# A change to a kernel

A Trainium2 kernel in Tile. Each change is traced through the code before it is run; then its result is given, and at the end why.

## The inputs

From the reference program:

~~~python
D_MODEL = 1024
BATCH = 1
SEQ = 256
DEPTH = 2
CHUNK = 64
N_MIXERS = 3
ALPHA = (2.0 * DEPTH) ** 0.25
BETA = (8.0 * DEPTH) ** -0.25
LN_EPS = 1e-5
RMS_EPS = 1e-6
SC_WIDTH = 3
MLA_HEADS = 8
QK_NOPE = 128
QK_ROPE = 64
V_HEAD = 128
Q_LORA = 3 * D_MODEL // 8
KV_LORA = D_MODEL // 4
ROPE_THETA = 10000.0
Q_BLOCK = 128
CONF_WIDTH = 31
D_FF = 4 * D_MODEL
N_A = len(range(0, DEPTH, N_MIXERS))
N_B = len(range(1, DEPTH, N_MIXERS))
N_C = len(range(2, DEPTH, N_MIXERS))
N_A_LAYERS = DEPTH // 2
N_B_LAYERS = DEPTH - N_A_LAYERS
EPS = 1e-6
D_RNN = D_MODEL
RG_HEADS = 4
RG_BLOCK = D_RNN // RG_HEADS
CONV_W = 4
RG_C = 8.0
HEAD_DIM = 128
N_HEADS = D_MODEL // HEAD_DIM
D_ATT = N_HEADS * HEAD_DIM
MOBA_BLOCK = 256
MOBA_TOPK = 3
Q_CHUNK = 16
NEG_INF = -1e30
_drawn_inputs = setup_inputs
def setup_inputs(seed=0):
    out = dict(first_inputs(seed))
    for name, value in second_inputs(seed + 1).items():
        if name != "x":
            out[name + "_2"] = value
    return out
def setup_inputs(seed=0):
    import zlib
    import numpy as np
    out = dict(_drawn_inputs(seed))
    spreads = {}
    factors = {'mla_g_q': 8.0,
     'mla_g_kv': 8.0,
     'mla_w_uk': 2.856,
     'norm_g_2': 8.0,
     'rg_conv_b_2': 7.553,
     'rg_b_a_2': 8.0,
     'rg_b_x_2': 8.0,
     'kv_norm_g_2': 8.0,
     'kv_mod_b_2': 8.0,
     'final_norm_g_2': 2.82}
    for name, (base, spread) in spreads.items():
        noise = np.random.default_rng([zlib.crc32(name.encode()), seed]).standard_normal(out[name].shape)
        drawn = base * np.exp(spread * noise) if base else spread * noise
        out[name] = jnp.asarray(drawn.astype(out[name].dtype))
    for name, factor in factors.items():
        out[name] = (out[name] * factor).astype(out[name].dtype)
    return out
~~~

## The kernel

This version passes the check below.

~~~python
import math
from contextlib import ExitStack
import concourse.bass as bass
import concourse.tile as tile
from concourse import mybir
from concourse.masks import make_identity
F32 = mybir.dt.float32
F32R = mybir.dt.float32r
BF16 = mybir.dt.bfloat16
AF = mybir.ActivationFunctionType
ALU = mybir.AluOpType
AX = mybir.AxisListType
PSUM = bass.MemoryType.PSUM
DRAM = bass.MemoryType.DRAM
P = 128
D = 1024
SEQ = 256
NF = 16
ALPHA = 4.0 ** 0.25
LN_EPS = 1e-5
RMS_EPS = 1e-6
MLA_SCALE = 192.0 ** -0.5
ATT_SCALE = 128.0 ** -0.5
RAW = 3
RING = 4
R_MIX, R_FF, R_NORM, R_KVN, R_FIN, R_MLA, R_MODB = 0, 4, 8, 10, 11, 12, 13
V_SH0, V_SC0, V_G0, V_KSH, V_KSC, V_SH1, V_SC1, V_G1 = range(8)
MOD_NORM = {V_SC0: R_NORM, V_KSC: R_KVN, V_SC1: R_NORM + 1}
def block_kernel(ctx, tc, d, out):
    nc = tc.nc
    PE, ACT, DVE, POOL = nc.tensor, nc.scalar, nc.vector, nc.gpsimd
    per = ctx.enter_context(tc.tile_pool(name="per", bufs=1))
    ring = ctx.enter_context(tc.tile_pool(name="ring", bufs=RING))
    psa = ctx.enter_context(tc.tile_pool(name="psa", bufs=4, space=PSUM))
    psm = ctx.enter_context(tc.tile_pool(name="psm", bufs=4, space=PSUM))
    drp = ctx.enter_context(tc.tile_pool(name="drp", bufs=1, space=DRAM))
    def bank(shape):
        return psm.tile(shape, F32, name="mm", tag="mm")
    entries = []
    index = {}
    def add(name, ap):
        index[name] = len([e for e in entries if e[0] == "w"])
        entries.append(("w", ap, name))
    def add_mod(v, q):
        entries.append(("m", d["mods"][v, q], (v, q)))
    mods = [(v, q) for v in range(8) for q in range(4)]
    def add_ff(layer):
        mine = mods[16 * layer:16 * layer + 16]
        for j in range(NF):
            add(f"f1_{layer}_{j}", d["ffa"][layer, j])
            if j >= 2:
                add(f"f2_{layer}_{j - 2}", d["ffb"][layer, j - 2])
                add_mod(*mine.pop(0))
                if j in (5, 9):
                    add_mod(*mine.pop(0))
        add(f"f2_{layer}_{NF - 2}", d["ffb"][layer, NF - 2])
        add(f"f2_{layer}_{NF - 1}", d["ffb"][layer, NF - 1])
    for p in range(4):
        for i, s in enumerate("chb"):
            if s == "b" and p in (1, 2):
                add(f"so{p - 1}", d["sc_out"][p - 1])
            add(f"s{s}{p}", d["sc_in"][3 * p + i])
    add("so2", d["sc_out"][2])
    add("so3", d["sc_out"][3])
    add_ff(0)
    add("mC", d["mla_c"])
    add("mA0", d["mla_a"][0])
    add("mA1", d["mla_a"][1])
    add("mP0", d["mla_p"][0])
    add("mQ", d["mla_q"])
    for p in range(1, 4):
        add(f"mP{p}", d["mla_p"][p])
        if p >= 2:
            add(f"mO{p - 2}", d["mla_o"][p - 2])
    add("mO2", d["mla_o"][2])
    add("mO3", d["mla_o"][3])
    add_ff(1)
    add("ru0", d["rg_in"][0])
    add("rg0", d["rg_in"][4])
    for h in range(1, 4):
        add(f"ru{h}", d["rg_in"][h])
        add(f"rx{h - 1}", d["rg_gate"][h - 1])
        if h >= 2:
            add(f"ro{h - 2}", d["rg_out"][h - 2])
        add(f"rg{h}", d["rg_in"][4 + h])
    add("rx3", d["rg_gate"][3])
    add("ro2", d["rg_out"][2])
    add("ro3", d["rg_out"][3])
    for p in range(4):
        for s, src, o in (("v", "w_kv", 4), ("k", "w_kv", 0), ("q", "att_in", 0), ("g", "att_in", 4)):
            add(f"a{s}{p}", d[src][o + p])
        if p:
            add(f"ao{p - 1}", d["att_out"][p - 1])
    add("ao3", d["att_out"][3])
    st = dict(dma=0, prep=0, wprep=0, freed=0)
    raws, ready = {}, {}
    freed_names = set()
    order = [e[2] for e in entries if e[0] == "w"]
    pend = []
    accs = {}
    def issue_dma(parts=1):
        i = st["dma"]
        if i >= len(entries):
            return
        st["dma"] += 1
        ap = entries[i][1]
        w = ap.shape[1]
        t = ring.tile([P, 2048], F32, name="raw", tag="raw", bufs=RAW)
        for k in range(parts):
            s = slice(k * w // parts, (k + 1) * w // parts)
            nc.sync.dma_start(t[:, s], ap[:, s])
        raws[i] = t
    def pieces(w):
        if w <= 1024:
            return [(0, w)]
        return [(0, w // 2), (w // 2, w)]
    def split(hi, lo, src):
        ACT.activation(hi, src, AF.Copy)
        DVE.tensor_tensor(lo, src, hi.bitcast(F32), ALU.subtract)
    def process():
        i = st["prep"]
        kind, ap, info = entries[i]
        w = ap.shape[1]
        if kind == "w":
            n = st["wprep"]
            if n >= RING and order[n - RING] not in freed_names:
                return None
            hi = ring.tile([P, 2048], F32R, name="whi", tag="whi")
            lo = ring.tile([P, 2048], F32R, name="wlo", tag="wlo")
            t = raws.pop(i)
            ps = pieces(w) if n > 0 else [(k * w // 4, (k + 1) * w // 4) for k in range(4)]
            for a, b in ps:
                split(hi[:, a:b], lo[:, a:b], t[:, a:b])
            ready[info] = (hi, lo)
            st["wprep"] += 1
        else:
            mod_part(raws.pop(i), *info)
        st["prep"] += 1
        issue_dma()
        return kind
    def pump(n=1):
        while n > 0 and st["prep"] < len(entries):
            k = process()
            if k is None:
                return
            if k == "w":
                n -= 1
        flush_mods()
    def get(name):
        while name not in ready:
            if process() is None:
                raise RuntimeError(f"{name} is used before a slot of the ring is free: {list(ready)}")
        return ready[name]
    def use(name, kt):
        hi, lo = get(name)
        w = entries_w[name]
        return (hi[:, :w].rearrange("p (k c) -> p k c", k=kt), lo[:, :w].rearrange("p (k c) -> p k c", k=kt))
    entries_w = {e[2]: e[1].shape[1] for e in entries if e[0] == "w"}
    def free(*names):
        for n in names:
            ready.pop(n)
            freed_names.add(n)
    x = [per.tile([P, D], F32, name=f"x{t}") for t in range(2)]
    a0 = [per.tile([P, 8, SEQ], F32R, name=f"a0{s}") for s in "hl"]
    cols = per.tile([P, 8, 12], F32, name="cols")
    ident = per.tile([P, P], F32, name="ident")
    identb = per.tile([P, P], BF16, name="identb")
    masks = per.tile([P, 2, P], BF16, name="masks")
    ones = per.tile([P, P], F32R, name="ones")
    cs = per.tile([P, 8], F32, name="cs")
    sp4 = per.tile([P, 8], F32, name="sp4")
    mhalf = per.tile([P, 1], F32, name="mhalf")
    POOL.memset(mhalf, -0.5)
    scratch = drp.tile([8, D], F32, name="scratch")
    def small(n=1):
        return per.tile([P, n], F32, name=f"small{n}", tag=f"small{n}", bufs=12)
    rowt = {}
    def load_row(key, src):
        t = per.tile([P, D], F32, name="row", tag="row", bufs=5)
        POOL.dma_start(t, src.partition_broadcast(P))
        rowt[key] = t
    def const_row(r):
        load_row(("c", r), d["rows"][r])
    def mod_row(v):
        load_row(("v", v), scratch[v])
    def mm_ws(ps, W, mov, nk):
        for n in range(2):
            c = slice(n * P, n * P + P)
            for k in range(nk):
                wh, wl = W[0][:, k, c], W[1][:, k, c]
                PE.matmul(ps[:, n, :], wh, mov[0][:, k, :], start=k == 0, stop=False)
                PE.matmul(ps[:, n, :], wh, mov[1][:, k, :], start=False, stop=False)
                PE.matmul(ps[:, n, :], wl, mov[0][:, k, :], start=False, stop=k == nk - 1)
    def mm_as(ps, W, sta, t, nk, k0=0, start=True, stop=True):
        s = slice(t * P, t * P + P)
        for k in range(nk):
            f, e = start and k == 0, stop and k == nk - 1
            ah, al = sta[0][:, k0 + k, s], sta[1][:, k0 + k, s]
            PE.matmul(ps, ah, W[0][:, k, :], start=f, stop=False)
            PE.matmul(ps, ah, W[1][:, k, :], start=False, stop=False)
            PE.matmul(ps, al, W[0][:, k, :], start=False, stop=e)
    def new_acc():
        return [[psa.tile([P, 512], F32, name="acc", tag="acc") for n in range(2)] for t in range(2)]
    def mm_out(acc, t, name, src, first, last):
        W = use(name, 2)
        s = slice(t * P, t * P + P)
        for k in range(2):
            f, e = first and k == 0, last and k == 1
            ah, al = src[0][:, k, s], src[1][:, k, s]
            for n in range(2):
                c = slice(n * 512, n * 512 + 512)
                PE.matmul(acc[t][n], ah, W[0][:, k, c], start=f, stop=False)
                PE.matmul(acc[t][n], ah, W[1][:, k, c], start=False, stop=False)
            for n in range(2):
                c = slice(n * 512, n * 512 + 512)
                PE.matmul(acc[t][n], al, W[0][:, k, c], start=False, stop=e)
    def transposed(src, dst, t, n):
        ps = bank([P, 4, P])
        for i in range(4):
            PE.transpose(ps[:, i, :], src[:, i * P:(i + 1) * P], ident)
        s = slice(t * P, t * P + P)
        split(dst[0][:, 4 * n:4 * n + 4, s], dst[1][:, 4 * n:4 * n + 4, s], ps)
    def ln_a(t, acc, g, b):
        sta = per.tile([P, 2, 6], F32, name="bnst", tag="bnst", bufs=2)
        mv, rs = small(2), small()
        for n in range(2):
            s = slice(n * 512, n * 512 + 512)
            DVE.scalar_tensor_tensor(x[t][:, s], x[t][:, s], ALPHA, acc[t][n], ALU.mult, ALU.add)
            DVE.bn_stats(sta[:, n, :], x[t][:, s])
        DVE.bn_aggr(mv, sta)
        POOL.tensor_scalar(rs, mv[:, 1:2], LN_EPS, None, ALU.add)
        POOL.tensor_tensor(rs, rs, mhalf, ALU.pow)
        for n in range(2):
            s = slice(n * 512, n * 512 + 512)
            DVE.scalar_tensor_tensor(x[t][:, s], x[t][:, s], mv[:, 0:1], g[:, s], ALU.subtract, ALU.mult)
        for n in range(2):
            s = slice(n * 512, n * 512 + 512)
            DVE.scalar_tensor_tensor(x[t][:, s], x[t][:, s], rs, b[:, s], ALU.mult, ALU.add)
    def ln_b(t, dst):
        for n in range(2):
            transposed(x[t][:, n * 512:n * 512 + 512], dst, t, n)
    def rstd_of(ss, n):
        ms, rs = small(), small()
        DVE.tensor_scalar(ms, ss[:, 0:1], 1.0 / n, RMS_EPS, ALU.mult, ALU.add)
        if ss.shape[1] == 2:
            DVE.scalar_tensor_tensor(ms, ss[:, 1:2], 1.0 / n, ms, ALU.mult, ALU.add)
        POOL.tensor_tensor(rs, ms, mhalf, ALU.pow)
        return rs
    def rms_x(t, wf):
        ss = small(2)
        for n in range(2):
            junk = wf()
            ACT.activation(junk, x[t][:, n * 512:n * 512 + 512], AF.Square, accum_out=ss[:, n:n + 1])
        return rstd_of(ss, D)
    def modulated(t, rs, G, B, wf):
        hs = []
        for n in range(2):
            s = slice(n * 512, n * 512 + 512)
            h = wf()
            DVE.scalar_tensor_tensor(h, x[t][:, s], rs, G[:, s], ALU.mult, ALU.mult)
            DVE.tensor_tensor(h, h, B[:, s], ALU.add)
            hs.append(h)
        return hs
    def mod_part(raw, v, q):
        if q == 0:
            accs[v] = ff_env["acc"]()
        acc = accs[v]
        for i in range(2):
            k = 2 * q + i
            w = raw[:, i * D:(i + 1) * D]
            if k == 0:
                DVE.tensor_scalar(acc, w, cs[:, 0:1], None, ALU.mult)
            else:
                DVE.scalar_tensor_tensor(acc, w, cs[:, k:k + 1], acc, ALU.mult, ALU.add)
        if q == 3:
            pend.append([0, v, None])
    ff_env = {}
    def flush_mods():
        for e in list(pend):
            age, v, hl = e
            env = ff_env
            if age == 0:
                acc = accs.pop(v)
                e[2] = []
                for n in range(2):
                    hi, lo = env["mh"](), env["ml"]()
                    split(hi, lo, acc[:, n * 512:n * 512 + 512])
                    bt = env["wf"]()
                    nc.sync.dma_start(bt[0:1, :], d["rows"][R_MODB + v:R_MODB + v + 1, n * 512:n * 512 + 512])
                    gt = None
                    if v in MOD_NORM:
                        gt = env["wf"]()
                        r = MOD_NORM[v]
                        nc.sync.dma_start(gt[0:1, :], d["rows"][r:r + 1, n * 512:n * 512 + 512])
                    e[2].append((hi, lo, bt, gt))
            elif age == 2:
                for n in range(2):
                    hi, lo, bt, gt = hl[n]
                    ps = bank([P, 512])
                    PE.matmul(ps, ones, hi, start=True, stop=False)
                    PE.matmul(ps, ones, lo, start=False, stop=True)
                    DVE.tensor_tensor(bt[0:1, :], bt[0:1, :], ps[0:1, :], ALU.add)
                    if gt is not None:
                        DVE.scalar_tensor_tensor(bt[0:1, :], bt[0:1, :], 1.0, gt[0:1, :], ALU.add, ALU.mult)
                    nc.sync.dma_start(scratch[v:v + 1, n * 512:n * 512 + 512], bt[0:1, :])
                pend.remove(e)
            e[0] += 1
    nc.scalar.dma_start(cols, d["cols"])
    with tc.tile_pool(name="start", bufs=1) as sp:
        xT = sp.tile([P, 8, SEQ], F32, name="xT")
        i0 = entries[0][1]
        t0 = ring.tile([P, 2048], F32, name="raw", tag="raw", bufs=RAW)
        for k in range(4):
            nc.scalar.dma_start(xT[:, 2 * k:2 * k + 2, :], d["xT"][:, 2 * k:2 * k + 2, :])
            nc.sync.dma_start(t0[:, 512 * k:512 * k + 512], i0[:, 512 * k:512 * k + 512])
        raws[0] = t0
        st["dma"] = 1
        for _ in range(RAW - 1):
            issue_dma()
        make_identity(nc, ident)
        whi = ring.tile([P, 2048], F32R, name="whi", tag="whi")
        wlo = ring.tile([P, 2048], F32R, name="wlo", tag="wlo")
        for k in range(4):
            s = slice(2 * k, 2 * k + 2)
            split(a0[0][:, s, :], a0[1][:, s, :], xT[:, s, :])
            c = slice(512 * k, 512 * k + 512)
            split(whi[:, c], wlo[:, c], t0[:, c])
    ready[order[0]] = (whi, wlo)
    raws.pop(0)
    st["prep"] = 1
    st["wprep"] = 1
    issue_dma()
    pump(RING - 1)
    for t in range(2):
        nc.scalar.dma_start(x[t], d["x"][t])
    DVE.tensor_copy(identb, ident)
    of = per.tile([P, P], F32, name="of")
    POOL.memset(of, 1.0)
    DVE.tensor_copy(ones, of)
    maskf = per.tile([P, 2, P], F32, name="maskf")
    nc.scalar.dma_start(maskf, d["masks"])
    DVE.tensor_copy(masks, maskf)
    for r in range(4):
        const_row(R_MIX + r if r < 2 else R_FF + r - 2)
    tiny = ctx.enter_context(tc.tile_pool(name="tiny", bufs=1))
    ACT.activation(cs, cols[:, :, 11], AF.Sigmoid)
    DVE.tensor_tensor(cs, cs, cols[:, :, 11], ALU.mult)
    lam = cols[:, :, 10]
    e_, z_, q_, s_, m_ = (tiny.tile([P, 8], F32, name=f"tiny{i}") for i in range(5))
    DVE.scalar_tensor_tensor(z_, lam, -1.0, lam, ALU.mult, ALU.min)
    POOL.memset(e_, math.e)
    POOL.tensor_tensor(e_, e_, z_, ALU.pow)
    DVE.tensor_scalar(z_, e_, 2.0, None, ALU.add)
    DVE.reciprocal(z_, z_)
    DVE.tensor_tensor(z_, z_, e_, ALU.mult)
    DVE.tensor_tensor(q_, z_, z_, ALU.mult)
    DVE.memset(s_, 1.0 / 19)
    for n in range(17, 0, -2):
        DVE.tensor_tensor(s_, s_, q_, ALU.mult)
        DVE.tensor_scalar(s_, s_, 1.0 / n, None, ALU.add)
    DVE.tensor_tensor(s_, s_, z_, ALU.mult)
    DVE.tensor_scalar(m_, lam, -1.0, 0.0, ALU.mult, ALU.max)
    DVE.scalar_tensor_tensor(sp4, s_, 2.0, m_, ALU.mult, ALU.add)
    DVE.tensor_scalar(sp4, sp4, 4.0, None, ALU.mult)
    def phase(es, nwf, **tags):
        pool = es.enter_context(tc.tile_pool(name="ph", bufs=1))
        def wf(shape=(P, 512)):
            return pool.tile(list(shape), F32, name="wf", tag="wf", bufs=nwf)
        def mk(tag, bufs):
            def f():
                return pool.tile([P, 512], F32R, name=tag, tag=tag, bufs=bufs)
            return f
        return pool, wf, {k: mk(k, b) for k, b in tags.items()}
    def hl(f):
        return [f["oh"](), f["ol"]()]
    def v3(t):
        return t.rearrange("p (a b) -> p a b", a=2)
    def pair(f, h, l):
        return [v3(f[h]()), v3(f[l]())]
    def finish(acc, names, srcs, first, after0):
        for i in range(2):
            mm_out(acc, 0, names[i], srcs[i], first and i == 0, i == 1)
        after0()
        for i in range(2):
            mm_out(acc, 1, names[i], srcs[i], first and i == 0, i == 1)
        free(*names)
    def hybrid_t(names, movs, t, wf):
        ps = bank([P, 512])
        for i, nm in enumerate(names):
            mm_as(ps[:, 256 * i:256 * i + 256], use(nm, 8), movs[i], t, 8)
        s = wf()
        ACT.activation(s, ps, AF.Copy)
        return s
    def hybrid_T(ss):
        out_ = []
        for i in range(2):
            ps = bank([P, 2, SEQ])
            for t in range(2):
                for n in range(2):
                    PE.transpose(ps[:, n, t * P:(t + 1) * P], ss[t][:, 256 * i + n * P:256 * i + n * P + P], ident)
            out_.append(ps)
        return out_
    def feed_forward(layer, acc_prev, env, ln_rows, start_ln):
        wf, f = env["wf"], env["f"]
        def relu2(ps):
            r, h = wf(), wf()
            hh = pair(f, "oh", "ol")
            ACT.activation(r, ps.rearrange("p a b -> p (a b)"), AF.Relu)
            DVE.tensor_tensor(h, r, r, ALU.mult)
            ACT.activation(hh[0].rearrange("p a b -> p (a b)"), r, AF.Square)
            DVE.tensor_tensor(hh[1].rearrange("p a b -> p (a b)"), h,
                              hh[0].rearrange("p a b -> p (a b)").bitcast(F32), ALU.subtract)
            return hh
        nm = [f"f1_{layer}_0", f"f1_{layer}_1"]
        start_ln(0)
        s0 = hybrid_t(nm, [a0, a0], 0, wf)
        start_ln(1)
        s1 = hybrid_t(nm, [a0, a0], 1, wf)
        free(*nm)
        pump(2)
        hid = {}
        acc = None
        for j in range(2, NF):
            ps = bank([P, 2, SEQ])
            mm_ws(ps, use(f"f1_{layer}_{j}", 8), a0, 8)
            free(f"f1_{layer}_{j}")
            if j == 2:
                pT = hybrid_T([s0, s1])
                hid[0] = relu2(pT[0])
                hid[1] = relu2(pT[1])
            hid[j] = relu2(ps)
            pump()
            if acc is None:
                acc = new_acc()
            nm2 = f"f2_{layer}_{j - 2}"
            for t in range(2):
                mm_out(acc, t, nm2, hid[j - 2], j == 2, False)
            del hid[j - 2]
            free(nm2)
            pump()
        return acc, [f"f2_{layer}_{NF - 2}", f"f2_{layer}_{NF - 1}"], [hid[NF - 2], hid[NF - 1]]
    def scores(qT, kT, mask, pe=None):
        banks = []
        for hh in range(2):
            ps = bank([P, 2, SEQ])
            for t in range(2):
                s = slice(t * P, t * P + P)
                o = ps[:, t, :]
                ql, qh = qT[1][:, hh, s], qT[0][:, hh, s]
                PE.matmul(o, qh, kT[0][:, hh, :], start=True, stop=False)
                PE.matmul(o, qh, kT[1][:, hh, :], start=False, stop=False)
                PE.matmul(o, ql, kT[0][:, hh, :], start=False, stop=False)
                if pe is not None:
                    qp, kp, pr = pe
                    r = slice(hh * 64, hh * 64 + 64)
                    PE.matmul(o, qp[0][r, pr, s], kp[0][r, :], start=False, stop=False)
                    PE.matmul(o, qp[0][r, pr, s], kp[1][r, :], start=False, stop=False)
                    PE.matmul(o, qp[1][r, pr, s], kp[0][r, :], start=False, stop=False)
                PE.matmul(o[:, s], identb, mask, start=False, stop=True)
            banks.append(ps)
        return banks
    def softmax(banks, scale, wf):
        res = []
        for hh in range(2):
            mx, nm, sm, rc = small(2), small(2), small(2), small(2)
            ps = banks[hh]
            for t in range(2):
                DVE.reduce_max(mx[:, t:t + 1], ps[:, t, :P * (t + 1)], axis=AX.X)
            DVE.tensor_scalar(nm, mx, -scale, None, ALU.mult)
            p = wf()
            for t in range(2):
                ACT.activation(p[:, P * t:P * t + P * (t + 1)], ps[:, t, :P * (t + 1)], AF.Exp,
                               bias=nm[:, t:t + 1], scale=scale, accum_out=sm[:, t:t + 1])
            res.append((p, sm, rc))
        for p, sm, rc in res:
            DVE.reciprocal(rc, sm)
            for t in range(2):
                s = slice(P * t, P * t + P * (t + 1))
                DVE.tensor_scalar(p[:, s], p[:, s], rc[:, t:t + 1], None, ALU.mult)
        return [r[0] for r in res]
    def attend(ps_, pts, vt):
        for hh in range(2):
            p = ps_[hh]
            pb = bank([P, 3, P])
            for i, c in enumerate((256, 0, 128)):
                PE.transpose(pb[:, i, :], p[:, c:c + P], ident)
            split(pts[hh][0][:, 1:4, :], pts[hh][1][:, 1:4, :], pb)
        o = bank([P, 2, SEQ])
        for hh in range(2):
            c = slice(hh * P, hh * P + P)
            for k in range(2):
                m = slice(2 - 2 * k, 4 - 2 * k)
                vh, vl = vt[0][:, k, c], vt[1][:, k, c]
                PE.matmul(o[:, hh, :], vh, pts[hh][0][:, m, :], start=k == 0, stop=False)
                PE.matmul(o[:, hh, :], vh, pts[hh][1][:, m, :], start=False, stop=False)
                PE.matmul(o[:, hh, :], vl, pts[hh][0][:, m, :], start=False, stop=k == 1)
        return o
    def prob_tiles(pool):
        pts = []
        for hh in range(2):
            pr = [pool.tile([P, 4, P], F32R, name=f"pt{hh}{s}") for s in "hl"]
            for t in pr:
                DVE.tensor_copy(t[:, 0, :], zero)
            pts.append(pr)
        return pts
    zero = per.tile([P, P], F32, name="zero")
    POOL.memset(zero, 0.0)
    es = ExitStack()
    pool, wf, f = phase(es, 10, oh=3, ol=3, mh=2, ml=2)
    ff_env.update(wf=wf, f=f, mh=f["mh"], ml=f["ml"],
                  acc=lambda: pool.tile([P, D], F32, name="macc", tag="macc", bufs=2))
    chp = [pool.tile([P, 2, SEQ + 2], F32, name=f"chp{i}") for i in range(2)]
    for t in chp:
        POOL.memset(t, 0.0)
    gs = {}
    acc = new_acc()
    for p in range(4):
        pc = bank([P, 2, SEQ])
        mm_ws(pc, use(f"sc{p}", 8), a0, 8)
        free(f"sc{p}")
        c_sb = wf()
        ACT.activation(c_sb, pc.rearrange("p a b -> p (a b)"), AF.Copy)
        pump()
        ph = bank([P, 2, SEQ])
        mm_ws(ph, use(f"sh{p}", 8), a0, 8)
        free(f"sh{p}")
        ch = chp[p % 2]
        DVE.tensor_tensor(ch[:, :, 2:], v3(c_sb), ph, ALU.mult)
        cv = v3(wf())
        for i in range(2):
            j = 2 * p + i
            DVE.tensor_scalar(cv[:, i, :], ch[:, i, 2:258], cols[:, j, 2:3], None, ALU.mult)
            DVE.scalar_tensor_tensor(cv[:, i, :], ch[:, i, 1:257], cols[:, j, 1:2], cv[:, i, :], ALU.mult, ALU.add)
            DVE.scalar_tensor_tensor(cv[:, i, :], ch[:, i, 0:256], cols[:, j, 0:1], cv[:, i, :], ALU.mult, ALU.add)
        pump()
        if p in (1, 2):
            for t in range(2):
                mm_out(acc, t, f"so{p - 1}", gs[p - 1], p == 1, False)
            free(f"so{p - 1}")
            pump()
        pb = bank([P, 2, SEQ])
        mm_ws(pb, use(f"sb{p}", 8), a0, 8)
        free(f"sb{p}")
        g = v3(wf())
        DVE.tensor_tensor(g, cv, pb, ALU.mult)
        gs[p] = pair(f, "oh", "ol")
        split(gs[p][0], gs[p][1], g)
        pump()
    def lnrows(base, i):
        return rowt[("c", base + 2 * i)], rowt[("c", base + 2 * i + 1)]
    def ln_start(acc, g, b):
        def run(t):
            if t == 0:
                ln_b(0, a0)
                ln_a(1, acc, g, b)
            else:
                ln_b(1, a0)
        return run
    g, b = lnrows(R_MIX, 0)
    finish(acc, ["so2", "so3"], [gs[2], gs[3]], False, lambda: ln_a(0, acc, g, b))
    acc2, names, srcs = feed_forward(0, acc, ff_env, None, ln_start(acc, g, b))
    const_row(R_MIX + 2)
    const_row(R_MIX + 3)
    g2, b2 = lnrows(R_FF, 0)
    finish(acc2, names, srcs, False, lambda: ln_a(0, acc2, g2, b2))
    while pend:
        flush_mods()
    ln_b(0, a0)
    pump(1)
    ln_a(1, acc2, g2, b2)
    es.close()
    es = ExitStack()
    pool, wf, f = phase(es, 8, qh=1, ql=1, kh=1, kl=1, vh=2, vl=2, oh=2, ol=2)
    a1 = [pool.tile([P, 8, SEQ], F32R, name=f"a1{s}") for s in "hl"]
    rope = pool.tile([P, 2, 2, 64], F32, name="rope")
    nc.sync.dma_start(rope, d["rope"])
    gq = pool.tile([P, 640], F32, name="gq")
    POOL.dma_start(gq, d["rows"][R_MLA, 0:640].partition_broadcast(P))
    pts = prob_tiles(pool)
    def down_c(t):
        pc = bank([P, 256])
        mm_as(pc, use("mC", 8), a0, t, 8)
        return pc
    def down_a(t):
        pa = bank([P, 448])
        mm_as(pa, use("mA0", 4), a0, t, 4, 0, True, False)
        mm_as(pa, use("mA1", 4), a0, t, 4, 4, False, True)
        return pa
    def norm_c(t, pc):
        ss, n = small(), wf()
        ACT.activation(n[:, :256], pc, AF.Square, accum_out=ss)
        rs = rstd_of(ss, 256)
        DVE.scalar_tensor_tensor(n[:, :256], pc, rs, gq[:, 384:640], ALU.mult, ALU.mult)
        return n
    def norm_a(t, pa):
        ss, n, m = small(), wf(), wf()
        ACT.activation(n[:, :384], pa[:, :384], AF.Square, accum_out=ss)
        rs = rstd_of(ss, 384)
        kp = pa[:, 384:448]
        C, S = rope[:, t, 0, :], rope[:, t, 1, :]
        DVE.tensor_tensor(m[:, 0:64], kp, C, ALU.mult)
        DVE.tensor_tensor(m[:, 64:96], kp[:, 32:64], S[:, 0:32], ALU.mult)
        DVE.tensor_tensor(m[:, 96:128], kp[:, 0:32], S[:, 32:64], ALU.mult)
        for i in range(2):
            DVE.tensor_tensor(n[:, 384 + 64 * i:448 + 64 * i], m[:, 0:64], m[:, 64:128], ALU.add)
        DVE.scalar_tensor_tensor(n[:, :384], pa[:, :384], rs, gq[:, :384], ALU.mult, ALU.mult)
        return n
    def put(n, t, k0, cnt):
        ps = bank([P, cnt, P])
        for i in range(cnt):
            PE.transpose(ps[:, i, :], n[:, i * P:(i + 1) * P], ident)
        s = slice(t * P, t * P + P)
        split(a1[0][:, k0:k0 + cnt, s], a1[1][:, k0:k0 + cnt, s], ps)
    pc0 = down_c(0)
    pa0 = down_a(0)
    ln_b(1, a0)
    nc0 = norm_c(0, pc0)
    na0 = norm_a(0, pa0)
    pc1 = down_c(1)
    free("mC")
    pump()
    nc1 = norm_c(1, pc1)
    pa1 = down_a(1)
    free("mA0", "mA1")
    put(nc0, 0, 4, 2)
    put(nc1, 1, 4, 2)
    put(na0, 0, 0, 4)
    na1 = norm_a(1, pa1)
    pump(2)
    cq = [a[:, 0:3, :] for a in a1]
    kp = [a[:, 3, :] for a in a1]
    ckv = [a[:, 4:6, :] for a in a1]
    qpe = [a[:, 0:4, :] for a in a0]
    def part(name, lo, hi, kt):
        return [w[:, lo:hi].rearrange("p (k c) -> p k c", k=kt) for w in get(name)]
    def up_kv(p):
        pk = bank([P, 2, SEQ])
        mm_ws(pk, part(f"mP{p}", 768, 1280, 2), ckv, 2)
        kT = pair(f, "kh", "kl")
        split(kT[0], kT[1], pk)
        pv = bank([P, 2, 256])
        for t in range(2):
            mm_as(pv[:, t, :], part(f"mP{p}", 1280, 1792, 2), ckv, t, 2)
        vt = pair(f, "vh", "vl")
        split(vt[0], vt[1], pv)
        return kT, vt
    def up_q(p):
        pq = bank([P, 2, SEQ])
        mm_ws(pq, part(f"mP{p}", 0, 768, 3), cq, 3)
        qT = pair(f, "qh", "ql")
        split(qT[0], qT[1], pq)
        return qT
    def q_pe(t):
        pq = bank([P, 8, 64])
        mm_as(pq.rearrange("p a b -> p (a b)"), use("mQ", 3), cq, t, 3)
        A, B = wf(), wf()
        A3, B3 = (y.rearrange("p (h c) -> p h c", h=8) for y in (A, B))
        C = rope[:, t, 0, :][:, None, :].to_broadcast([P, 8, 64])
        S = rope[:, t, 1, :][:, None, :].to_broadcast([P, 8, 64])
        DVE.tensor_tensor(A3, pq, C, ALU.mult)
        DVE.tensor_tensor(B3[:, :, 0:32], pq[:, :, 32:64], S[:, :, 0:32], ALU.mult)
        DVE.tensor_tensor(B3[:, :, 32:64], pq[:, :, 0:32], S[:, :, 32:64], ALU.mult)
        DVE.tensor_tensor(A, A, B, ALU.add)
        return A
    kT, vt = up_kv(0)
    A0 = q_pe(0)
    put(na1, 1, 0, 4)
    A1 = q_pe(1)
    free("mQ")
    qT = up_q(0)
    free("mP0")
    transposed(A0, qpe, 0, 0)
    transposed(A1, qpe, 1, 0)
    pump(2)
    os_ = {}
    acc = None
    for p in range(4):
        sb = scores(qT, kT, masks[:, 0, :], (qpe, kp, p))
        pr = softmax(sb, MLA_SCALE, wf)
        v_p = vt
        if p < 3:
            qT = up_q(p + 1)
            kT, vt = up_kv(p + 1)
            free(f"mP{p + 1}")
            pump()
        if p in (1, 3):
            if acc is None:
                acc = new_acc()
            q = 0 if p == 1 else 1
            for t in range(2):
                mm_out(acc, t, f"mO{q}", os_[q], q == 0, False)
            free(f"mO{q}")
            pump()
        o = attend(pr, pts, v_p)
        os_[p] = pair(f, "oh", "ol")
        split(os_[p][0], os_[p][1], o)
    const_row(R_FF + 2)
    const_row(R_FF + 3)
    g3, b3 = lnrows(R_MIX, 1)
    finish(acc, ["mO2", "mO3"], [os_[2], os_[3]], False, lambda: ln_a(0, acc, g3, b3))
    es.close()
    es = ExitStack()
    pool, wf, f = phase(es, 10, oh=3, ol=3, mh=2, ml=2)
    ff_env.update(wf=wf, f=f, mh=f["mh"], ml=f["ml"],
                  acc=lambda: pool.tile([P, D], F32, name="macc", tag="macc", bufs=2))
    acc4, names, srcs = feed_forward(1, acc, ff_env, None, ln_start(acc, g3, b3))
    mod_row(V_SC0)
    mod_row(V_SH0)
    g4, b4 = lnrows(R_FF, 1)
    finish(acc4, names, srcs, False, lambda: ln_a(0, acc4, g4, b4))
    while pend:
        flush_mods()
    G, B = rowt[("v", V_SC0)], rowt[("v", V_SH0)]
    def h_of(t, wf):
        rs = rms_x(t, wf)
        return modulated(t, rs, G, B, wf)
    hs0 = h_of(0, wf)
    for n in range(2):
        transposed(hs0[n], a0, 0, n)
    ln_a(1, acc4, g4, b4)
    s0 = hybrid_t(["ru0", "rg0"], [a0, a0], 0, wf)
    hs1 = h_of(1, wf)
    for n in range(2):
        transposed(hs1[n], a0, 1, n)
    s1 = hybrid_t(["ru0", "rg0"], [a0, a0], 1, wf)
    pT = hybrid_T([s0, s1])
    free("ru0", "rg0")
    es.close()
    es = ExitStack()
    pool, wf, f = phase(es, 14, oh=3, ol=3, uh=2, ul=2)
    upad = [pool.tile([P, 2, SEQ + 4], F32, name=f"upad{i}") for i in range(2)]
    for t in upad:
        POOL.memset(t[:, :, 0:3], 0.0)
    mod_row(V_G0)
    mod_row(V_KSC)
    mod_row(V_KSH)
    mod_row(V_SC1)
    ucs, sgs, ys = {}, {}, {}
    def conv_u(h, pu):
        up = upad[h % 2]
        ACT.activation(up[:, :, 3:259], pu, AF.Copy)
        uc = v3(wf())
        for i in range(2):
            j = 2 * h + i
            DVE.tensor_scalar(uc[:, i, :], up[:, i, 3:259], cols[:, j, 6:7], cols[:, j, 7:8], ALU.mult, ALU.add)
            for k in range(3):
                DVE.scalar_tensor_tensor(uc[:, i, :], up[:, i, 2 - k:258 - k], cols[:, j, 5 - k:6 - k], uc[:, i, :],
                                         ALU.mult, ALU.add)
        uT = pair(f, "uh", "ul")
        split(uT[0], uT[1], uc)
        ucs[h] = (uc, uT)
    def gate_g(h, pg):
        sg = v3(wf())
        ACT.activation(sg, pg, AF.Sigmoid)
        DVE.tensor_tensor(sg, sg, pg, ALU.mult)
        sgs[h] = sg
    def recur(h):
        uc, uT = ucs.pop(h)
        ra, gi = v3(wf()), v3(wf())
        for gate, dst, b in ((0, ra, 8), (1, gi, 9)):
            ps = bank([P, 2, SEQ])
            mm_ws(ps, part(f"rx{h}", 512 * gate, 512 * gate + 512, 2), uT, 2)
            for i in range(2):
                ACT.activation(dst[:, i, :], ps[:, i, :], AF.Sigmoid, bias=cols[:, 2 * h + i, b:b + 1])
        free(f"rx{h}")
        for i in range(2):
            ACT.activation(ra[:, i, :], ra[:, i, :], AF.Tanh, scale=sp4[:, 2 * h + i:2 * h + i + 1])
        DVE.tensor_tensor(gi, gi, uc, ALU.mult)
        sq, w = v3(wf()), v3(wf())
        ACT.activation(sq, ra, AF.Sqrt)
        DVE.tensor_scalar(w, ra, 1.0, None, ALU.add)
        DVE.reciprocal(w, w)
        DVE.tensor_scalar(ra, w, 2.0, -1.0, ALU.mult, ALU.add)
        DVE.tensor_tensor(w, w, gi, ALU.mult)
        DVE.scalar_tensor_tensor(w, sq, 2.0, w, ALU.mult, ALU.mult)
        for i in range(2):
            DVE.tensor_tensor_scan(sq[:, i, :], ra[:, i, :], w[:, i, :], 0.0, ALU.mult, ALU.add)
        sg = sgs.pop(h)
        DVE.tensor_tensor(sq, sq, sg, ALU.mult)
        ys[h] = pair(f, "oh", "ol")
        split(ys[h][0], ys[h][1], sq)
    conv_u(0, pT[0])
    gate_g(0, pT[1])
    pump(2)
    acc = new_acc()
    for h in range(1, 4):
        pu = bank([P, 2, SEQ])
        mm_ws(pu, use(f"ru{h}", 8), a0, 8)
        free(f"ru{h}")
        recur(h - 1)
        conv_u(h, pu)
        pump(2)
        if h >= 2:
            for t in range(2):
                mm_out(acc, t, f"ro{h - 2}", ys[h - 2], h == 2, False)
            free(f"ro{h - 2}")
            pump()
        pg = bank([P, 2, SEQ])
        mm_ws(pg, use(f"rg{h}", 8), a0, 8)
        free(f"rg{h}")
        gate_g(h, pg)
        pump()
    recur(3)
    pump()
    gate = rowt[("v", V_G0)]
    def residual(t, acc, gate, wf):
        for n in range(2):
            s = slice(n * 512, n * 512 + 512)
            y = wf()
            DVE.tensor_tensor(y, acc[t][n], gate[:, s], ALU.mult)
            DVE.tensor_tensor(x[t][:, s], x[t][:, s], y, ALU.add)
    finish(acc, ["ro2", "ro3"], [ys[2], ys[3]], False, lambda: residual(0, acc, gate, wf))
    es.close()
    es = ExitStack()
    pool, wf, f = phase(es, 10, qh=1, ql=1, kh=1, kl=1, vh=2, vl=2, oh=2, ol=2)
    a1 = [pool.tile([P, 8, SEQ], F32R, name=f"a1{s}") for s in "hl"]
    pts = prob_tiles(pool)
    mod_row(V_SH1)
    Gk, Bk = rowt[("v", V_KSC)], rowt[("v", V_KSH)]
    G1, B1 = rowt[("v", V_SC1)], rowt[("v", V_SH1)]
    pv = bank([P, 2, 256])
    nk = []
    for t in range(2):
        if t == 1:
            residual(1, acc, gate, wf)
        rs = rms_x(t, wf)
        hk = modulated(t, rs, Gk, Bk, wf)
        for n in range(2):
            transposed(hk[n], a0, t, n)
        mm_as(pv[:, t, :], use("av0", 8), a0, t, 8)
        ps = bank([P, 512])
        mm_as(ps[:, 0:256], use("ak0", 8), a0, t, 8)
        h1 = modulated(t, rs, G1, B1, wf)
        for n in range(2):
            transposed(h1[n], a1, t, n)
        mm_as(ps[:, 256:512], use("aq0", 8), a1, t, 8)
        s = wf()
        ACT.activation(s, ps, AF.Copy)
        nk.append(s)
    vt = pair(f, "vh", "vl")
    split(vt[0], vt[1], pv)
    free("av0", "ak0", "aq0")
    pk, pq = hybrid_T(nk)
    kT = pair(f, "kh", "kl")
    split(kT[0], kT[1], pk)
    qT = pair(f, "qh", "ql")
    split(qT[0], qT[1], pq)
    mod_row(V_G1)
    const_row(R_FIN)
    pump(3)
    acc = new_acc()
    os_ = {}
    for p in range(4):
        if p:
            pv = bank([P, 2, 256])
            pk, pq = bank([P, 2, SEQ]), bank([P, 2, SEQ])
            mm_ws(pk, use(f"ak{p}", 8), a0, 8)
            kT = pair(f, "kh", "kl")
            split(kT[0], kT[1], pk)
            mm_ws(pq, use(f"aq{p}", 8), a1, 8)
            qT = pair(f, "qh", "ql")
            split(qT[0], qT[1], pq)
            for t in range(2):
                mm_as(pv[:, t, :], use(f"av{p}", 8), a0, t, 8)
            free(f"av{p}", f"ak{p}", f"aq{p}")
            vt = pair(f, "vh", "vl")
            split(vt[0], vt[1], pv)
        sb = scores(qT, kT, masks[:, 1, :])
        pr = softmax(sb, ATT_SCALE, wf)
        pg = bank([P, 2, SEQ])
        mm_ws(pg, use(f"ag{p}", 8), a1, 8)
        free(f"ag{p}")
        sg = v3(wf())
        ACT.activation(sg, pg, AF.Sigmoid)
        DVE.tensor_tensor(sg, sg, pg, ALU.mult)
        pump(2)
        if p in (1, 2):
            for t in range(2):
                mm_out(acc, t, f"ao{p - 1}", os_[p - 1], p == 1, False)
            free(f"ao{p - 1}")
            pump()
        o = attend(pr, pts, vt)
        of_ = v3(wf())
        DVE.tensor_tensor(of_, sg, o, ALU.mult)
        os_[p] = pair(f, "oh", "ol")
        split(os_[p][0], os_[p][1], of_)
        pump(2)
    gate1, fin = rowt[("v", V_G1)], rowt[("c", R_FIN)]
    def last(t):
        residual(t, acc, gate1, wf)
        rs = rms_x(t, wf)
        for n in range(2):
            s = slice(n * 512, n * 512 + 512)
            y = wf()
            DVE.scalar_tensor_tensor(y, x[t][:, s], rs, fin[:, s], ALU.mult, ALU.mult)
            nc.sync.dma_start(out[0, t * P:(t + 1) * P, s], y)
    finish(acc, ["ao2", "ao3"], [os_[2], os_[3]], False, lambda: last(0))
    last(1)
    es.close()
def kernel(**inputs):
    import numpy as _np
    import concourse.bacc as _bacc
    from concourse.bass_utils import run_bass_kernel_spmd as _run
    A = {k: _np.asarray(v) for k, v in inputs.items()}
    f32 = _np.float32
    def ws(w):
        k, n = w.shape
        return w.reshape(k // P, P, n // 256, 256).transpose(2, 1, 0, 3).reshape(n // 256, P, -1)
    def os(w):
        k, n = w.shape
        return w.reshape(k // 256, 2, P, n).transpose(0, 2, 1, 3).reshape(k // 256, P, -1)
    def kt(w):
        k, n = w.shape
        return w.reshape(k // P, P, n).transpose(1, 0, 2).reshape(P, -1)
    def col(v):
        return v.reshape(8, P).T
    x = A["x"][0]
    sci = ws(A["sc_w_in"][0])
    w_uq = A["mla_w_uq"][0].reshape(384, 8, 192)
    nope = w_uq[:, :, :128].reshape(384, 1024)
    pe = w_uq[:, :, 128:].reshape(384, 512)
    dkv = A["mla_w_dkv"][0]
    down = _np.concatenate([A["mla_w_dq"][0], dkv[:, 256:]], axis=1)
    wuk, wuv = A["mla_w_uk"][0].reshape(256, 1024), A["mla_w_uv"][0].reshape(256, 1024)
    mod_w, mod_b, kvw, kvb = A["mod_w_2"], A["mod_b_2"], A["kv_mod_w_2"], A["kv_mod_b_2"]
    s = [slice(i * D, (i + 1) * D) for i in range(3)]
    vec_w = [mod_w[0][:, s[0]], mod_w[0][:, s[1]], mod_w[0][:, s[2]], kvw[:, s[0]], kvw[:, s[1]],
             mod_w[1][:, s[0]], mod_w[1][:, s[1]], mod_w[1][:, s[2]]]
    vec_b = [mod_b[0][s[0]], mod_b[0][s[1]], mod_b[0][s[2]], kvb[s[0]], kvb[s[1]],
             mod_b[1][s[0]], mod_b[1][s[1]], mod_b[1][s[2]]]
    mla_row = _np.concatenate([A["mla_g_q"][0], A["mla_g_kv"][0], _np.zeros(D - 640, f32)])
    rows = []
    for g, b in (("ln_mix_g", "ln_mix_b"), ("ln_ff_g", "ln_ff_b")):
        for i in range(2):
            rows += [A[g][i], A[b][i]]
    rows += [A["norm_g_2"][0], A["norm_g_2"][1], A["kv_norm_g_2"], A["final_norm_g_2"], mla_row] + vec_b
    cols = [col(A["sc_conv_w"][0][k]) for k in range(3)]
    cols += [col(A["rg_conv_w_2"][0][k]) for k in range(4)]
    cols += [col(A[n][0]) for n in ("rg_conv_b_2", "rg_b_a_2", "rg_b_x_2", "rg_lambda_2")]
    cols += [col(A["c_2"][0])]
    wa, wx = A["rg_w_a_2"][0], A["rg_w_x_2"][0]
    pos = _np.arange(SEQ, dtype=f32)
    inv = f32(10000.0) ** (-_np.arange(0, 64, 2, dtype=f32) / f32(64))
    ang = pos[:, None] * inv[None, :]
    c_, s_ = _np.cos(ang), _np.sin(ang)
    rope = _np.stack([_np.concatenate([c_, c_], 1), _np.concatenate([-s_, s_], 1)], 1).astype(f32)
    rope = rope.reshape(2, P, 2, 64).transpose(1, 0, 2, 3)
    i = _np.arange(P)
    chunk = _np.where(i[None, :] // 64 > i[:, None] // 64, -1e30, 0.0)
    tri = _np.where(i[None, :] > i[:, None], -1e30, 0.0)
    masks = _np.stack([chunk, tri], 1).astype(f32)
    data = {
        "x": x.reshape(2, P, D),
        "xT": x.T.reshape(8, P, SEQ).transpose(1, 0, 2),
        "sc_in": _np.stack([sci[o + p] for p in range(4) for o in (4, 8, 0)]),
        "sc_out": os(A["sc_w_out"][0]),
        "ffa": _np.stack([ws(w) for w in A["ff_w1"]]),
        "ffb": _np.stack([os(w) for w in A["ff_w2"]]),
        "mla_c": kt(dkv[:, :256]),
        "mla_a": _np.stack([kt(down[:512]), kt(down[512:])]),
        "mla_q": kt(pe),
        "mla_p": _np.stack([_np.concatenate([kt(w[:, 256 * p:256 * p + 256]) for w in (nope, wuk, wuv)], 1)
                            for p in range(4)]),
        "mla_o": os(A["mla_w_o"][0]),
        "rg_in": ws(A["rg_w_in_2"][0]),
        "rg_gate": _np.stack([_np.concatenate([kt(wa[h]), kt(wx[h])], 1) for h in range(4)]),
        "rg_out": os(A["rg_w_out_2"][0]),
        "w_kv": ws(A["w_kv_2"]),
        "att_in": ws(A["att_w_in_2"][0]),
        "att_out": os(A["att_w_out_2"][0]),
        "mods": _np.stack([os(w) for w in vec_w]),
        "rows": _np.stack(rows),
        "cols": _np.stack(cols, 2),
        "rope": rope,
        "masks": masks,
    }
    nc = _bacc.Bacc("TRN2", target_bir_lowering=False, num_devices=1)
    arrays, d = {}, {}
    for name, a in data.items():
        a = _np.ascontiguousarray(a)
        arrays[f"in_{name}_dram"] = a
        d[name] = nc.dram_tensor(f"in_{name}_dram", a.shape, mybir.dt.from_np(a.dtype), kind="ExternalInput").ap()
    out = nc.dram_tensor("out_0_dram", (1, SEQ, D), F32, kind="ExternalOutput").ap()
    with tile.TileContext(nc) as tc, ExitStack() as ctx, tc.manual_schedule():
        block_kernel(ctx, tc, d, out)
    r = _run(nc, [arrays], core_ids=[0])
    return r.results[0]["out_0_dram"]
~~~

## The check

Each version is built for the chip and then run in the instruction-level simulator with its race detector on. The run must end, and the outputs must be finite and agree with the reference within bounds. A version can fail by a data race, a semaphore race, a deadlock, NaN or inf, wrong values, a read of memory that it has not written, or a refusal by the build. The simulator fills memory that was never written with NaN and refuses most reads of bytes that still belong to an earlier tile. Tile gives a tile its slot at its first write; tiles of one tag take their slots in the order in which the code first writes them, while other ready work may be reordered; a deadlock over slots is found when the kernel is built.

## Change 1, to the kernel above

~~~diff
--- before.py
+++ after.py
@@ -119,14 +119,16 @@
         DVE.tensor_tensor(lo, src, hi.bitcast(F32), ALU.subtract)
     def process():
         i = st["prep"]
+        if i == len(entries):
+            return None
         kind, ap, info = entries[i]
         w = ap.shape[1]
         if kind == "w":
             n = st["wprep"]
             if n >= RING and order[n - RING] not in freed_names:
                 return None
-            hi = ring.tile([P, 2048], F32R, name="whi", tag="whi")
-            lo = ring.tile([P, 2048], F32R, name="wlo", tag="wlo")
+            hi = ring.tile([P, 2048], F32R, name=f"wh_{info}", tag="whi")
+            lo = ring.tile([P, 2048], F32R, name=f"wl_{info}", tag="wlo")
             t = raws.pop(i)
             ps = pieces(w) if n > 0 else [(k * w // 4, (k + 1) * w // 4) for k in range(4)]
             for a, b in ps:
@@ -138,7 +140,7 @@
         st["prep"] += 1
         issue_dma()
         return kind
-    def pump(n=1):
+    def pump(n=99):
         while n > 0 and st["prep"] < len(entries):
             k = process()
             if k is None:
@@ -263,6 +265,8 @@
         return hs
     def mod_part(raw, v, q):
         if q == 0:
+            while len(accs) >= 2:
+                flush_mods()
             accs[v] = ff_env["acc"]()
         acc = accs[v]
         for i in range(2):
@@ -276,7 +280,7 @@
             pend.append([0, v, None])
     ff_env = {}
     def flush_mods():
-        for e in list(pend):
+        for e in pend[:1]:
             age, v, hl = e
             env = ff_env
             if age == 0:
@@ -318,8 +322,8 @@
         for _ in range(RAW - 1):
             issue_dma()
         make_identity(nc, ident)
-        whi = ring.tile([P, 2048], F32R, name="whi", tag="whi")
-        wlo = ring.tile([P, 2048], F32R, name="wlo", tag="wlo")
+        whi = ring.tile([P, 2048], F32R, name="wh_first", tag="whi")
+        wlo = ring.tile([P, 2048], F32R, name="wl_first", tag="wlo")
         for k in range(4):
             s = slice(2 * k, 2 * k + 2)
             split(a0[0][:, s, :], a0[1][:, s, :], xT[:, s, :])
~~~

### Trace

1. The hunks, in order.
- `process`: returns `None` when `i == len(entries)`; `hi` and `lo` get the names `wh_{info}` and `wl_{info}`, with tags `whi`/`wlo`, shape [128, 2048] and `RING` = 4 unchanged.
- `pump`: the default `n` goes from 1 to 99. Touches every bare `pump()`, the order of splits and `mod_part` calls, tag `raw`, and the number of `flush_mods` calls relative to entries.
- `mod_part`: at `q == 0`, flushes while `len(accs) >= 2`. Touches tag `macc` (bufs 2).
- `flush_mods`: handles only `pend[:1]`. Touches `mh`, `ml` (bufs 2), `wf` (bufs 10), PSUM tag `mm`, DRAM `scratch`.
- Start block: names `wh_first`, `wl_first`, same tags.

2. Names and end guard. The tags are explicit, so slot sharing is as before, and each tile is written by `split` before `ready[...]` hands it out. `pump` tests `st["prep"] < len(entries)` before `process`, so the guard is reached only from `get` for a missing name.

3. How far does `pump(99)` run? It stops at `if n >= RING and order[n - RING] not in freed_names: return None`. A slot is therefore rewritten only after `free`, which follows the traced readers. On `k is None` the line is `return`, before `flush_mods()`. A bare `pump()` now always ends on `None` until the entries run out, so it never flushes. Previously `pump(1)` flushed after one weight. Flushes remain only in an explicit `pump(n)` that completes, in the new `while` of `mod_part`, and in `while pend`.

4. Does the ring ever hold the wrong four? Weights are prepared in list order and a bare `pump()` now fills the ring to the first unfreed slot; `get` still calls `process` on demand. A name needed in use order has `order[n-4]` freed exactly as before, since the `free` calls did not move. The `RuntimeError` is not newly reached.

5. Entry order of layer 0: f1_0, f1_1, f1_2, f2_0, m(0,0), f1_3, f2_1, m(0,1), f1_4, f2_2, m(0,2), f1_5, f2_3, m(0,3), m(1,0), f1_6, f2_4, m(1,1), f1_7, f2_5, m(1,2), f1_8, f2_6, m(1,3), f1_9, f2_7, m(2,0), m(2,1), then m(2,2), m(2,3), m(3,0), m(3,1), m(3,2), m(3,3) after f2_8 to f2_13. That is 14 + 2 = 16 parts, matching `mods[0:16]`.

6. First mods. After `finish` frees so2 and so3, the ring has f1_0, f1_1 prepared; `free(*nm)` and `pump(2)` prepare f1_2 and f2_0, and flush an empty `pend`. At j = 2 the first `pump()` runs m(0,0), f1_3, f2_1, m(0,1) and stops at f1_4, which needs f2_0's predecessor order: weights run f1_2, f2_0, f1_3, f2_1, f1_4, so f1_4 needs f1_2, already freed. Corrected: f1_4 is prepared too, and the stop is at f2_2, which needs f2_0. The second pump prepares f2_2, runs m(0,2), stops at f1_5. In general the first pump of trip j prepares f1_{j+2}, the second prepares f2_j and the mods behind it. `ff_env` is already set, and `cs` was written before phase one.

7. `accs` and `pend` in layer 0.
- j = 3: m(0,3) gives `pend` = [v0, age 0]; m(1,0) finds `len(accs)` = 1 and takes the second `macc` slot.
- j = 6: m(1,3), `pend` = [v0, v1].
- j = 7: m(2,0) finds 2. One flush: v0 age 0, `accs.pop(0)`, splits into mh/ml slots 0 and 1, allocates `bt` twice from `wf` (v0 is not in `MOD_NORM`), each written by a DMA. Age becomes 1, `len(accs)` = 1, the loop ends. v2 reuses v0's `macc` slot after the splits that read it.
- j = 9: m(2,3), `pend` = [v0 age 1, v1, v2].
- j = 10: m(3,0) finds {1, 2}. Flush: v0 age 1 to 2. Flush: v0 age 2, matmuls, `bt` read, stored, removed. Flush: v1 age 0, four `wf` tiles. The loop terminates.

8. `mh`/`ml`: v1's tiles are written after v0's `PE.matmul(ps, ones, hi, ...)` are traced, because only the head of `pend` moves. Two slots suffice.

9. Can v0's `bt` tiles keep their `wf` slots from the end of j = 7 to the end of j = 10? `wf` has 10 slots in this phase: `phase(es, 10, ...)`. `relu2` takes two per trip, `r, h = wf(), wf()`. Between `bt` allocation and last use: trips 8, 9, 10 give 6 allocations. With the two `bt`, the span is 8 tiles, within 10, so even strict rotation does not reach the first `bt`: it would be reused by the tenth later tile, and only 7 later tiles precede its read.

10. v1's tiles, allocated at the end of j = 10 in the order bt0, gt0, bt1, gt1. The next flush: m(3,1), m(3,2), m(3,3) have `q != 0`. Trips 11 to 15 call only bare pumps, which end on `None` at an MLA weight (mC needs f2_12... freed later). The next flush is `while pend` after `finish`. Trips 11 to 15 allocate 10 `wf` tiles. So bt0 is followed by 3 + 10 = 13 allocations before its read, more than a rotation of 10.

11. Is this a slot deadlock? In a strict rotation, the tenth tile after bt0 (r of j = 14) would wait for bt0's release, which needs `DVE.tensor_tensor(bt[0:1, :], ...)` traced after the loop. That add needs only `ones`, hi, lo, a `mm` bank and `bt`, but under `tc.manual_schedule()` it may sit behind the blocked work; `mm` tiles are also first written in code order, so its bank comes after those of j = 15. Tile, however, gives a slot at first write from the tag's shared free slots. Live `wf` tiles at that time: 4 held plus r and h of a trip or two, at most 8 of 10. Each r and h is released after `relu2`'s own instructions, so later tiles find free slots. The passing code's hold of the `bt` tiles does not settle the allocation rule, since there the hold lasted two pumps. The free-pool reading closes the suspicion; whether `manual_schedule` alters it is not among the printed lines.

12. `while pend` in layer 0: v1 finishes, v2 and v3 each go through ages 0, 1, 2; all before `es.close()`. `scratch[0..3]` are written before `mod_row(V_SC0)`, which comes after `feed_forward(1)`.

13. Layer 1. Can m(4,0) run with the closed pool? It sits behind f2_1_0, the fourth ff weight, which needs mO3 freed; that happens in `finish`, and the next pump is inside `feed_forward(1)` after `ff_env.update`. v4 to v7 repeat step 7; v5 and v6's holds differ only in counts (v4 holds 4 over 6 allocations, v5 holds 2 over 10). `while pend` drains before `mod_row(V_G0)`, `V_KSC`, `V_KSH`, `V_SC1`, so every `scratch` row is stored first.

14. Tag `raw`: each `process` pops one raw tile and issues one DMA; three stay outstanding, consumed in order. The `bank` in the age-2 flush is consumed at once, beside at most two live `mm` banks.

15. Weighing. Values are unchanged, and ring, `macc`, `mh`/`ml` and `scratch` orders close. The riskiest access is v1's four `wf` tiles held over ten allocations; `phase(es, 10, ...)` leaves six free slots against two per trip. A pass is forecast, with a build-time slot deadlock as the alternative if slots rotate strictly.

Verdict before the run: it passes the check (chance of passing: 66 in 100).

### Result

The version passed the check.

## Why change 1 passed

A near version deadlocked:

~~~text
DeadlockException: Deadlock detected!
Tile macc_1918 (needed by I-1919, InstTensorScalarPtr from kernel.py::272) is waiting for a slot of tag 'macc' (without tag= or offset=, a tile's tag is its name) of pool 'ph' (bufs=2); all of that tag's slots are held by macc_1339, macc_1513.
Tile raw_1921 (needed by I-1922, InstDMACopy from kernel.py::111) is waiting for a slot of tag 'raw' (without tag= or offset=, a tile's tag is its name) of pool 'ring' (bufs=3); all of that tag's slots are held by raw_1819, raw_1884, raw_1916.
If the tiles on a line above must be live at the same time, raise bufs= for their tag or give some of them another tag.
[cut]
~~~

From that version to this one:

~~~diff
--- before.py
+++ after.py
@@ -120,4 +120,6 @@
     def process():
         i = st["prep"]
+        if i == len(entries):
+            return None
         kind, ap, info = entries[i]
         w = ap.shape[1]
@@ -264,4 +266,6 @@
     def mod_part(raw, v, q):
         if q == 0:
+            while len(accs) >= 2:
+                flush_mods()
             accs[v] = ff_env["acc"]()
         acc = accs[v]
@@ -277,5 +281,5 @@
     ff_env = {}
     def flush_mods():
-        for e in list(pend):
+        for e in pend[:1]:
             age, v, hl = e
             env = ff_env
~~~

The weak point is tag `macc`, with `bufs=2`. In the printed version a bare `pump()` ends on `if k is None: return` and skips `flush_mods()`, so finished accumulators stay in `accs`. Only the age-0 branch of `flush_mods` (`acc = accs.pop(v)`, then `split`) reads an accumulator last and frees its slot.

In layer 0, v0 and v1 are complete by j = 6, and m(2,0) arrives at j = 7. The line `while len(accs) >= 2: flush_mods()` traces v0's splits before v2's first write, so a slot has been released. The near version lacks it: its message shows `macc_1918`, needed by an `InstTensorScalarPtr` (the tile's first write, the `k == 0` `DVE.tensor_scalar`), waiting while `macc_1339` and `macc_1513` hold both slots. `raw_1921` likely waits downstream, because the blocked `mod_part` keeps its raw tile.

The rule, from the message and the code: when a tile of a tag is first written, the last reads that free one of its `bufs` slots must not be stuck behind that write.

`pend[:1]` keeps `mh`/`ml` (bufs 2) to one vector's tiles. With `list(pend)`, the flush at j = 7 would split v0 and v1 together, four tiles per tag (not run). The near version's deadlock arises at build, so no program results.

On a chip. No chip run of this version is shown, and a pass in the simulator leaves that open.

The trace in hindsight. Steps 7 and 8 decided it: the `while` frees a `macc` slot before v2, and `pend[:1]` fits `mh`/`ml` in two slots. Step 6 first put the stop at f1_4, which is false, and then corrected it: the first pump of j = 2 runs m(0,0), f1_3, f2_1, m(0,1), f1_4 and stops at f2_2. Step 10 is wrong about where the pumps of trips 11 to 15 stop: those of trips 11 to 13 and the first of trip 14 stop at feed-forward weights, and mC waits for f1_15, not f2_12; they all still end on `None`, so its count of `wf` tiles holds. Step 13 names v5 and v6, but the long holds of layer 1 are those of v4 and v5, as its counts say. Step 11 rested on how Tile assigns slots under `manual_schedule`. The pass settles it for this build: v1's four `wf` tiles held over ten later allocations caused no slot deadlock.

To carry over. When a change alters how often a deferred consumer such as `flush_mods` is traced, count for each tag the tiles still held at every first write against its `bufs`, including early returns that skip the consumer.
